# A change to a kernel

A Trainium2 kernel in raw Bass. Each change is traced through the code before it is run; then its result is given, and at the end why.

## The inputs

From the reference program:

~~~python
D_MODEL = 2048
BATCH = 1
SEQ = 256
DEPTH = 1
CHUNK = 64
Q_BLOCK = 128
ROPE_THETA = 10000.0
EPS = 1e-6
MIX_WIDTH = D_MODEL
HEAD_DIM = 128
A_WIDTH = MIX_WIDTH // 2
B_WIDTH = MIX_WIDTH - A_WIDTH
A_HEADS = A_WIDTH // HEAD_DIM
B_HEADS = B_WIDTH // HEAD_DIM
IDX_HEADS = 16
IDX_DIM = 64
TOPK_MAX = 256
SPLITS = (A_WIDTH, A_WIDTH, A_WIDTH, A_WIDTH, IDX_HEADS * IDX_DIM, IDX_DIM, IDX_HEADS,
          B_WIDTH, B_WIDTH, B_WIDTH, B_WIDTH)
N_IN = sum(SPLITS)
GRID_W = 64
N_Q_HEADS = 8
N_KV_HEADS = 2
Q_PER_KV = N_Q_HEADS // N_KV_HEADS
ATTN_W = N_Q_HEADS * HEAD_DIM
KV_W = N_KV_HEADS * HEAD_DIM
HYENA_W = D_MODEL - ATTN_W
HYENA_GROUPS = 8
HYENA_ORDER = 2
SHORT_TAPS = 3
FILTER_EMB = 33
FILTER_HIDDEN = 64
DECAY_TARGET = 1e-2
FAST_DECAY_PCT = 0.3
SLOW_DECAY_PCT = 1.5
IN_W = (HYENA_ORDER + 1) * HYENA_W + ATTN_W + 2 * KV_W + 2 * D_MODEL
D_FF = -(-8 * D_MODEL // (3 * 256)) * 256
_drawn_inputs = setup_inputs
def setup_inputs(seed=0):
    out = dict(first_inputs(seed))
    for name, value in second_inputs(seed + 1).items():
        if name != "x":
            out[name + "_2"] = value
    return out
def setup_inputs(seed=0):
    import zlib
    import numpy as np
    out = dict(_drawn_inputs(seed))
    spreads = {}
    factors = {'ada_b': 3.035,
     'norm_g': 7.099,
     'q_norm_g': 8.0,
     'k_norm_g': 8.0,
     'idx_k_norm_g': 8.0,
     'hgrn_lb_logits': 8.0,
     'hgrn_norm_g': 26.101,
     'b_gate_2': 64.0,
     'hy_conv_b_2': 51.432,
     'flt_b1_2': 64.0,
     'flt_b2_2': 64.0,
     'flt_b3_2': 64.0,
     'flt_freq_2': 64.0,
     'q_norm_g_2': 46.018,
     'k_norm_g_2': 37.933,
     'mix_norm_g_2': 3.631,
     'flt_w1_2': 8.0,
     'flt_w2_2': 8.0,
     'flt_w3_2': 8.0,
     'flt_w4_2': 8.0,
     'ffn_norm_g_2': 8.0}
    for name, (base, spread) in spreads.items():
        noise = np.random.default_rng([zlib.crc32(name.encode()), seed]).standard_normal(out[name].shape)
        drawn = base * np.exp(spread * noise) if base else spread * noise
        out[name] = jnp.asarray(drawn.astype(out[name].dtype))
    for name, factor in factors.items():
        out[name] = (out[name] * factor).astype(out[name].dtype)
    return out
~~~

## The kernel

This version passes the check below. Parts that the changes do not touch are left out, as marked.

~~~python
import itertools
import math
from contextlib import ExitStack
import numpy as np
import concourse.bass as bass
from concourse import mybir
from concourse.alu_op_type import AluOpType as ALU
F32 = mybir.dt.float32
F32R = mybir.dt.float32r
I32 = mybir.dt.int32
ACT = mybir.ActivationFunctionType
AX = mybir.AxisListType
P = 128
SEQ = 256
TT = SEQ // P
D = 2048
KT = D // P
# ... lines 18 to 20 left out
A_W = 1024
# ... lines 22 to 27 left out
R_Q = I_W + IDX_H
R_F, R_I, R_G = R_Q + A_W, R_Q + 2 * A_W, R_Q + 3 * A_W
N_IN = R_G + A_W
# ... lines 31 to 38 left out
EMB, HID = 33, 64
FK = 3
# ... lines 41 to 44 left out
PARTS = CK // HT
HRING = 4
FT_MAIN = 32
NEG = -1.0e30
ADA_GATE = 4
ADA_RING = 6
H1_TURNED = (13, 14, 15)
SPREAD_AT = 12
ADA_AT = (2, 0, 1, 1, 1, 1, 1, 1)
FIRST_CHUNKS_AT = (15, 17, 19, 21)
N_ADA = 3 * D // GW
REPLACED = -3.4e38
MASKED = -3.0e38
PI_1, PI_2, PI_3 = 3.140625, 9.67502593994140625e-4, 1.509957990978376432e-7
ROUND = 12582912.0
SIN_C = (-1.6666666666666666e-1, 8.333333333333333e-3, -1.984126984126984e-4, 2.755731922398589e-6,
         -2.505210838544172e-8, 1.6059043836821613e-10)
ROWS_A = (("norm_g", KT), ("mix_norm_g_2", KT), ("ffn_norm_g_2", KT), ("hy_conv_w_2", 72))
ROWS_B = (("hy_conv_b_2", 24), ("hy_bias_2", 8), ("ada_b", 2 * KT), ("hgrn_norm_g", 1), ("hgrn_lb_logits", 2 * A_W // P))
C_NORM, C_MIX, C_FFN, C_CW, C_CB, C_HB, C_AB, C_HG, C_LB = 0, KT, 2 * KT, 3 * KT, P, P + 24, P + 32, P + 32 + 2 * KT, P + 33 + 2 * KT
IQ_W = (GW + IDX_D + IDX_H) // 2
GROUPS_IN = ([(R_F + GW * q, GW) for q in range(2)] + [(R_Q + GW * q, GW) for q in range(2)]
             + [(R_I + GW * q, GW) for q in range(2)] + [(I_Q + GW + IQ_W, IQ_W), (I_Q + GW, IQ_W), (I_Q, GW)]
             + [(A_Q + GW * q, GW) for q in range(8)]
             + [(R_G + GW * q, GW) for q in range(2)])
IN_F, IN_RQ, IN_RI, IN_S, IN_IQ, IN_Q, IN_K, IN_V, IN_AG, IN_RG = 0, 2, 4, 6, 7, 9, 11, 13, 15, 17
F_AT = 19
D_AT = (25, 29, 33, 40)
TURN_AT = (36, 47)
HEAD_AT = 50
OUT_AT = HEAD_AT + 2 * NH + 5
GATE_AT = [20 + 7 * i // 2 for i in range(4 * ADA_GATE)]
GATE_SUM_AT = 82
INDEX_AT = (86, 90, 104)
QK_AT = 117
K_SCALED_AT = (118, 124)
K_LATE_AT = 121
K_LATE_STEP = 3
AT_AT = 124
MIX_AT = 146
LEAD = 3
STREAMS = ("v", "x1", "x0")
GROUPS_I2 = ([(HY * p + GW * q, GW) for p in (2, 1, 0) for q in range(2)] + [(B_Q + GW * q, GW) for q in range(3)]
# ... lines 88 to 103 stand in the diff
Y_AT = 132
YA_AT = 133
class Gemm:
    chunks = 0
    groups_before = 0
    def __init__(self, sources, k_tiles, groups, columns=None, halved=False):
        self.halved = halved
        self.sources, self.cpg, self.groups, self.columns = sources, k_tiles // CK, groups, columns
        self.parts = PARTS * self.cpg
        self.c0, self.g0 = Gemm.chunks, Gemm.groups_before
        self.n0 = PARTS * self.c0
        Gemm.chunks += self.cpg * groups
        Gemm.groups_before += groups
    def source(self, j):
        v, c0 = self.sources[j % len(self.sources)]
        return v, self.columns[j][0] if self.columns else c0 + GW * (j // len(self.sources))
    def width(self, j):
        return self.columns[j][1] if self.columns else GW
    def part(self, j, n=0):
        if self.halved and j < 2:
            half, rest = divmod(n, self.parts // 2)
            return self.n0 + self.parts * half + self.parts // 2 * j + rest
        return self.n0 + self.parts * j + n
    def last(self, j):
        return self.part(j, self.parts - 1)
    def end(self):
        return self.part(self.groups)
class Spare:
    def __init__(self, work):
        self.work, self.left, self.since, self.over = work, 0.0, 0, False
    def step(self, part, share=1e9):
        self.left = min(self.left + share, max(share, 1.2))
        while not self.over and self.left > 0 and self.since <= part:
            x = next(self.work, None)
            if x is None:
                self.over = True
            elif isinstance(x, int):
                self.since = x
            else:
                self.left -= x
    def rest(self):
        for _ in self.work:
            pass
        self.over = True
def build(nc, a, out):
    Gemm.chunks = Gemm.groups_before = 0
    ctx = ExitStack()
    with ctx:
# ... lines 152 to 156 left out
        qaT = sb("qaT", [P, NH, SEQ], F32, st)
# ... lines 158 to 163 left out
        x_res = sb("x_res", [P, TT, D])
# ... lines 165 to 219 left out
        sb("weights_below", [P, HRING * HT * GW], F32, st)
        sc_pT1 = sb("sc_pT1", [P, 4, TT, P], F32, st)
        st.close()
        st = ExitStack()
        sb("attention_below", [P, HRING * HT * GW], F32, st)
        sc_s = sb("sc_s", [P, 4, SEQ], F32, st)
        sc_p = sb("sc_p", [P, 4, SEQ], F32, st)
        sc_pT = sb("sc_pT", [P, 4, TT, P], F32, st)
        st.close()
        st = ExitStack()
        sb("taps_below", [P, HRING * HT * GW], F32, st)
        hf = sb("hf", [P, TT, HY], F32, st)
        hb = sb("hb", [P, TT, HY], F32, st)
        st.close()
        ring_end = ctx.enter_context(nc.sbuf_tensor("ring_room", [P, 2 * HRING * HT * GW], F32))
        st = ExitStack()
        h_hi = sb("h_hi", [P, KT, SEQ], F32R, st)
        h_lo = sb("h_lo", [P, KT, SEQ], F32R, st)
        st.close()
        st = ExitStack()
        sb("mod_rows_below", [P, KT - 4, SEQ], F32, st)
        mod_rows = sb("mod_rows", [P, 2, GW], F32, st)
        st.close()
        h_room = ctx.enter_context(nc.sbuf_tensor("h_room", [P, 2 * KT * SEQ], F32))
        st = ExitStack()
        raw = sb("raw", [P, RING, CK, GW], F32, st)
        st.close()
        raw_lo = sb("raw_lo", [P, RING, CK, GW], F32R)
        st = ExitStack()
        sb("hbuf_below", [P, TT, D], F32, st)
        rows_a = sb("rows_a", [P, P], F32, st)
        rows_b = sb("rows_b", [P, P], F32, st)
        w1_rows = sb("w1_rows", [EMB, P], F32, st)
        st.close()
        st = ExitStack()
        proj = sb("proj", [P, TT, N_IN], F32, st)
        trig = sb("trig", [P, 2, TT, 96], F32, st)
        gains = sb("gains", [P, 4, HD], F32, st)
        st.close()
        gate_raw = [proj[:, c, A_Q:A_Q + CK * GW].rearrange("p (k n) -> p k n", k=CK) for c in range(2)]
        lb, lb_cols = proj[:, :, I_Q:I_Q + A_W], cols[:, C_LB:C_LB + 2 * A_W // P].rearrange("p (q c) -> p q c", q=2)
        ada_raw = [proj[:, t, c:c + 2 * A_W] for t, c in ((0, R_Q), (0, R_I), (1, R_Q), (1, R_I), (1, A_Q), (1, A_V))]
        kc = proj[:, :, R_F:R_F + A_W]
        lf = ka = proj[:, :, A_G:A_G + A_W]
# ... lines 264 to 272 stand in the diff
        sc_s1 = sc_r
        sc_p1 = proj[:, 1, I_Q:I_Q + A_W].rearrange("p (a n) -> p a n", a=4)
        sel_add = sc_i
        sn_filter = xtmp[:].rearrange("p a n -> p (a n)")[:, 0:5 * P].rearrange("p (a n) -> p a n", a=5)
        st = ExitStack()
        proj_r = sb("proj_r", [P, TT, N_IN], F32R, st)
        st.close()
        lf_hi = proj_r[:, :, I_Q:I_Q + A_W]
        st = ExitStack()
        hbuf = sb("hbuf", [P, TT, D], F32, st)
        st.close()
        st = ExitStack()
        proj2 = sb("proj2", [P, TT, N_IN2], F32, st)
        ax = sb("ax", [P, 2, TT, HD // 2], F32, st)
        gains2 = sb("gains2", [P, 2, HD], F32, st)
        dft = sb("dft", [P, 2, TT, SEQ], F32, st)
        turns2 = sb("turns2", [P, 2, HD], F32, st)
        sq_junk2 = sb("sq_junk2", [P, HD], F32, st)
        st.close()
        st = ExitStack()
        hid_hi = sb("hid_hi", [P, FT_MAIN, SEQ], F32R, st)
        hid_lo = sb("hid_lo", [P, FT_MAIN, SEQ], F32R, st)
        act_t = sb("act_t", [P, 3, TT, GW], F32, st)
        st.close()
        gate_bias_slot = [gate[:, 2 * GW + q * GW:2 * GW + q * GW + GW] for q in range(2)]
        decay = proj2[:, :, B_G:B_G + HY]
        kc_f, ks_f = (proj2[:, :, B_G + (2 + q) * HY:B_G + (3 + q) * HY] for q in range(2))
        z_tok = proj2[:, :, 0:HY]
        x0T = [proj2[:, c // 4, HY + (c % 4) * SEQ:HY + (c % 4) * SEQ + SEQ] for c in range(8)]
        q2T, k2T, v2 = (proj2[:, :, c:] for c in (B_Q, B_K, B_V))
        w4 = gate
        dft_t = gate[:, 0:2 * TT * SEQ].rearrange("p (a t n) -> p a t n", a=2, t=TT)
        merged = proj2[:, :, 0:D]
        y_t = [proj2[:, c // 4, D + (c % 4) * SEQ:D + (c % 4) * SEQ + SEQ] for c in range(8)]
        ps = [ctx.enter_context(nc.psum_tensor(f"ps{i}", [P, TT, GW], F32)) for i in range(2)]
        pm = [ctx.enter_context(nc.psum_tensor(f"pm{i}", [P, GW], F32)) for i in range(4)]
        mod_sums, mod_turns = (ps[1][:, 1], pm[3]), (ps[1][:, 0], pm[3])
        w1v = a["w_in"].rearrange("a (c k p) n -> (a c) p k n", k=CK, p=P)
        w2v = a["w_in_2"].rearrange("a (c k p) n -> (a c) p k n", k=CK, p=P)
        def view(name):
            return a[name].rearrange("a (c k p) n -> (a c) p k n", k=CK, p=P)
        g_in = Gemm([(w1v, 0)], KT, len(GROUPS_IN), GROUPS_IN, halved=True)
        g_o = Gemm([(view("w_out"), 0)], KT, 4)
        g_i2 = Gemm([(w2v, 0)], KT, len(GROUPS_I2), GROUPS_I2)
# ... lines 317 to 346 left out
        def stream(sp, gm, beside=None):
            for j in range(2 if gm.halved else 0, gm.groups):
                for c in range(gm.cpg):
                    load(sp, gm, j, c)
                if beside is not None:
                    beside(j)
        def load(sp, gm, j, c):
            k = gm.part(j, PARTS * c) // PARTS
            if k >= RING:
                sp.wait_ge(mm_done, PARTS * (k + 1 - RING))
            v, o = gm.source(j)
            sp.dma_start(raw[:, k % RING, :, 0:gm.width(j)], v[c][:, :, o:o + gm.width(j)]).then_inc(landed[k % RING], 16)
# ... lines 359 to 375 left out
        def multiply_group(pe, gm, j, stat, before=None, beside=None, rows=False, ns=None):
# ... lines 377 to 416 left out
        def multiply(pe, gm, stat, before=None, beside=None):
            for j in range(gm.groups):
                multiply_group(pe, gm, j, stat, before if j == 0 else None, beside)
        filled = sem("filled")
# ... lines 421 to 427 left out
        def bank(pe, key, reader):
            u = len(order)
            if u == EARLY_UNITS + 1:
                pe.wait_ge(sig("mod_ready"), 2)
# ... lines 432 to 447 left out
        def sig(name):
            if name not in signals:
                signals[name] = sem(name)
            return signals[name]
# ... lines 452 to 465 left out
        def mix_rows_of(u):
            return proj[:, :, (A_Q if u < 4 else R_Q) + 2 * HD * (u % 4):][:, :, 0:2 * HD]
        AT_STEPS = [(t, NH // 2 * half + h) for half in range(2) for t in range(TT) for h in range(NH // 2)]
# ... lines 469 to 476 left out
        def _(pe):
# ... lines 478 to 492 left out
            def turn_vectors():
                pe.wait_ge(sig("rows_in"), 16 * 12)
                pe.wait_ge(sig("rows_clear"), 3)
                for key, t_, n in (("ra", rows_a, P), ("rb", rows_b, P)):
                    nc.tensor.transpose(bank(pe, key, "v")[:, 0:n], t_[:], ident[:]).then_inc(filled, 1)
                nc.tensor.transpose(bank(pe, "w1", "v")[:, 0:EMB], w1_rows[:], ident[0:EMB, 0:EMB]).then_inc(filled, 1)
            pe.wait_ge(sig("c_silu"), 1)
            pe.wait_ge(sig("sums_clear"), 2)
            def sum_rows(i):
                half, k = divmod(i, KT)
                pe.wait_ge(ada_landed[i % ADA_RING], 16 * (i // ADA_RING + 1))
                for q in range(CK):
                    m = mm(mod_sums[half][CHUNK // 2 * q:CHUNK // 2 * q + 1, :], c_sig[:, k:k + 1],
                           ada_raw[i % ADA_RING][:, q * GW:q * GW + GW], start=(k == 0), stop=(k == KT - 1), skip_group_check=True)
                m.then_inc(ada_used, 1)
            def turn_sums(half):
                pe.wait_ge(sig("mod_read"), half + 1)
                for q in range(CK):
                    m = nc.tensor.transpose(mod_turns[half][:, q * P:q * P + P], mod_rows[:, half, q * P:q * P + P], ident[:])
                m.then_inc(sig("mod_turned"), 1)
            for i in range(KT):
# ... lines 514 to 521 left out
                if i in H1_TURNED:
                    pe.wait_ge(sig("h1_rows"), 1)
# ... lines 524 to 565 left out
            def turn_scaled(n):
                for x, (name, src) in enumerate((("qa", qa), ("ka", ka), ("qb", proj[:, :, R_Q:R_Q + A_W]))):
# ... lines 568 to 571 left out
            def inside(h):
                pe.wait_ge(sig("decays"), 16)
                evacuated(pe, g_in, IN_RI + h // 4)
                for q in range(2):
                    b = bank(pe, ("ds", h, q), "v")
                    part = slice(CHUNK * q, CHUNK * q + CHUNK)
                    for t in range(TT - q):
                        m = mm(b[:, t * HD:t * HD + HD], kc[part, t, h * HD:h * HD + HD],
                               proj[part, t, R_I + h * HD:R_I + h * HD + HD])
# ... lines 581 to 589 left out
            def recur(h):
# ... lines 591 to 593 left out
                for t in range(TT):
                    mm(b[:, t * HD:t * HD + HD], at_buf[:, TT * (h % 2) + t], proj[:, t, R_I + h * HD:R_I + h * HD + HD])
# ... lines 596 to 601 left out
            def index():
                for u in range(IDX_H // 4):
                    yield INDEX_AT[0] + u // 2
                    pe.wait_ge(sig("qi_roped"), 1)
                    turn_heads_unit("qi", proj[:, :, I_Q:I_Q + A_W], u, "a")
# ... lines 607 to 630 left out
            def attend_beside():
                for x, (name, c0) in enumerate((("q", A_Q), ("k", A_K))):
                    for u in range(NH // 2 if x == 0 else NH // 4):
                        yield QK_AT + 3 * x + u // 2
                        pe.wait_ge(sig("qk_roped"), x + 1)
                        turn_heads_unit(name, proj[:, :, c0:c0 + A_W], u, "a")
                drained(("k", NH // 4 - 1))
                n = len(AT_STEPS)
                for i in range(n + 6):
                    yield AT_AT + i
                    if 0 <= i - K_LATE_STEP < NH // 4:
                        pe.wait_ge(sig("qk_roped"), 3)
                        turn_heads_unit("k", proj[:, :, A_K:A_K + A_W], NH // 4 + i - K_LATE_STEP, "a")
# ... lines 644 to 655 left out
                    if 0 <= i - 6 < n:
# ... lines 657 to 659 left out
                        for c in range(t + 1):
                            m = mm(b[:, 0:HD], sc_pT1[:, (i - 6) % 4, c], proj[:, c, A_V + h * HD:A_V + h * HD + HD],
# ... lines 662 to 671 left out
            def block_one():
# ... lines 673 to 678 left out
                yield from rows_turned("h2", x_res, H2_PARTS, lambda u: pe.wait_ge(sig("h2_added"), u // 2 + 1))
# ... lines 680 to 694 left out
            for j in range(2):
                for n in range(g_in.parts // 2):
                    for i in itertools.islice(left, ADA_AT[g_in.part(j, n)]):
                        sum_rows(i)
                    if j == 1 and n == 0:
                        pe.wait_ge(sig("mod_ready"), 1)
# ... lines 701 to 715 left out
            def filter_spectrum():
                for n in range(2):
                    yield i2(LAYER_AT[n])
                    pe.wait_ge(sig(f"sin{n + 1}"), 1)
                    mm(bank(pe, ("layer", n), "v")[:, 0:P], w23[:, n], h3T[:]).then_inc(filled, 1)
                for n in range(4):
                    yield i2(TAPS_AT + n)
# ... lines 723 to 726 left out
                    for odd, t in ((1, 0), (0, 1), (0, 0), (1, 1)):
                        part = slice(HID * t, HID * t + HID)
# ... lines 729 to 732 left out
                yield i2(NORM_AT)
# ... lines 734 to 738 left out
                for i in range(8):
                    yield i2(SPEC_AT + i)
# ... lines 741 to 746 left out
            def hyena():
# ... lines 748 to 760 left out
                for i in range(8):
                    yield i2(ZSPEC_AT + i + 2 * (i // 4))
# ... lines 763 to 766 left out
                for c in range(8):
                    yield i2(CONV_AT + c)
# ... lines 769 to 820 left out
            def block_two():
                yield from rows_turned("mg", merged, MG_PARTS, lambda u: pe.wait_ge(sig("merged_rows"), u // 2 + 1))
                yield from rows_turned("h3", x_res, H3_PARTS, lambda u: evacuated(pe, g_o2, u // 2))
# ... lines 824 to 856 left out
        def _(dve):
# ... lines 858 to 868 left out
            def sine(sn, dst, arg, w, cos_w, last):
                n_, m_, r_, r2, q_ = (sn[:, q, 0:w] for q in range(5))
# ... lines 871 to 885 left out
                link(v.tensor_scalar(q_, r2, SIN_C[5], None, ALU.mult))
                yield 1.0
                for c in SIN_C[4::-1]:
                    link(v.scalar_tensor_tensor(q_, q_, c, r2, ALU.add, ALU.mult))
                    yield 0.5
                link(v.tensor_tensor(q_, q_, r_, ALU.mult))
                link(v.tensor_tensor(q_, q_, r_, ALU.add))
# ... lines 893 to 901 left out
                last(v.tensor_tensor(dst, q_, m_, ALU.mult))
# ... lines 903 to 947 left out
            def normalise(name):
# ... lines 949 to 953 left out
                for t in range(TT):
                    link(v.tensor_scalar(hbuf[:, t], x_res[:, t], hs[:, 0, t:t + 1], None, ALU.mult))
# ... lines 956 to 1001 left out
            for t_ in (rows_a, rows_b):
                v.memset(t_[:], 0.0).then_inc(sig("rows_clear"), 1)
# ... lines 1004 to 1012 left out
            v.tensor_copy(w1T[:, 0, 0:EMB], content(dve, "w1", "v")[:, 0:EMB]).then_inc(used["v"], 1)
            drained("w1")
            w_, wh_, wl_ = (w1T[:, q, 0:EMB] for q in range(3))
# ... lines 1016 to 1044 left out
            ki = proj[:, :, I_K:I_K + IDX_D].rearrange("p t (h d) -> p t h d", d=IDX_D)
# ... lines 1046 to 1052 left out
            def modulation(half):
                dve.wait_ge(ada_used, KT * (half + 1))
                v.tensor_copy(mod_rows[:, half], mod_sums[half][:, :]).then_inc(sig("mod_read"), 1)
                dve.wait_ge(sig("mod_turned"), half + 1)
                m, c = (x.rearrange("p (s h q j) -> p s h q j", s=2, h=2, q=2)[:, :, half] for x in (mod_cols[:], cols[:, C_AB:C_AB + 2 * KT]))
                for s_ in range(2):
                    turned = mod_turns[half][:, :].rearrange("p (j q r) -> p q j r", j=CK, q=CK)[:, 2 * s_:2 * s_ + 2, :, 0]
                    link(v.tensor_tensor(m[:, s_], turned, c[:, s_], ALU.add))
                k = slice(KT // 2 * half, KT // 2 * half + KT // 2)
                v.scalar_tensor_tensor(g_col[:, k], mod_cols[:, KT:2 * KT][:, k], 1.0, cols[:, C_NORM:C_NORM + KT][:, k], ALU.add, ALU.mult)\
                 .then_inc(sig("mod_ready"), 1)
                dve.wait_ge(sig("mod_ready"), half + 1)
            for half in range(2):
                modulation(half)
                for n in range(KT // 4 * half, KT // 4 * half + KT // 4):
                    low(dve, g_in, 0, n)
                    low_of_first(n)
                for n in range(KT // 4) if half == 0 else ():
# ... lines 1071 to 1088 left out
            def recurrence():
                for t in range(TT):
                    yield F_AT + 2 * t
                    dve.wait_ge(sig("rf_sig"), 1)
                    f = proj[:, t, R_F:R_F + A_W]
# ... lines 1094 to 1106 left out
                for m, (n, t) in enumerate(((0, 0), (0, 1), (1, 0), (1, 1))):
# ... lines 1108 to 1111 left out
                    qc = proj[:, t, R_Q + n * GW:R_Q + n * GW + GW]
# ... lines 1113 to 1117 left out
                for h in range(NH + 1):
# ... lines 1119 to 1141 left out
                    if h >= 1:
                        yield HEAD_AT + 2 * h + 1 + LEAD
                        b = content(dve, ("oT", h - 1), "v")
                        v.tensor_copy(heads(proj, R_Q)[:, :, h - 1], b[:, 0:TT * HD].rearrange("p (t d) -> p t d", d=HD))\
                         .then_inc(used["v"], 1)
                drained(("oT", NH - 1))
                dve.sem_inc(sig("or_ready"), 1)
# ... lines 1149 to 1191 left out
            def attend_beside():
                n = len(AT_STEPS)
                for i in range(n + 6):
# ... lines 1195 to 1206 left out
                    if i >= 6:
# ... lines 1208 to 1213 left out
                        v.scalar_tensor_tensor(heads(proj, A_Q)[:, t, h], b[:, 0:HD], rs[:, x:x + 1],
                                               heads(proj, A_G)[:, t, h], ALU.mult, ALU.mult).then_inc(used["v"], 1)
# ... lines 1216 to 1218 left out
            def gate_recurrence(n):
                evacuated(dve, g_in, IN_RG + n)
                for t in range(TT):
                    for h in range(4 * n, 4 * n + 4):
                        o = heads(proj, R_Q)[:, t, h]
                        i = v.scalar_tensor_tensor(o, o, ho[:, t, h:h + 1], heads(proj, R_G)[:, t, h], ALU.mult, ALU.mult)
# ... lines 1225 to 1251 left out
            def queries_and_keys():
# ... lines 1253 to 1256 left out
                link(v.tensor_scalar(iw[:], proj[:, :, I_W:I_W + IDX_H], IDX_H ** -0.5, None, ALU.mult))
# ... lines 1258 to 1262 left out
                def turn_queries(h):
                    for t in range(TT):
                        rotate(heads(proj, I_Q, IDX_H, IDX_D)[:, t, h:h + 8], cos_i[:, t], sin_i[:, t])
# ... lines 1266 to 1279 left out
                for x, (c0, j0) in enumerate(((A_Q, IN_Q), (A_K, IN_K))):
                    def turn_half(q):
                        for t in range(TT):
                            rotate_gained(heads(proj, c0)[:, t, 4 * q:4 * q + 4], x, t)
# ... lines 1284 to 1324 left out
            def residual(gm, name, gated):
                def step(j):
                    pair = multiplied(dve, gm, j)
                    o = slice(GW * j, GW * j + GW)
                    x = x_res[:, :, o]
# ... lines 1330 to 1352 left out
            def filter_taps():
                yield i2(SINE_AT[0])
                dve.wait_ge(sig("f_cols_in"), 16 * 8)
                dve.wait_ge(sig("z_used"), EMB // FK)
                yield from hidden_layer(0)
                for n in range(1, 3):
                    yield i2(SINE_AT[n])
                    yield from hidden_layer(n)
                dve.wait_ge(sig("decay_in"), 16)
                for i in range(4 * TT):
                    yield i2(TAPS_AT + i // 2 + LEAD)
# ... lines 1364 to 1369 left out
                yield i2(ABS_AT)
                link(v.memset(hb[0:1, 0], 0.0))
                w4v = w4[:].rearrange("p (t n) -> p t n", t=TT)
                for t in range(TT):
                    v.scalar_tensor_tensor(w4v[:, t], hf[:, t], -1.0, hf[:, t], ALU.mult, ALU.max).then_inc(v_chain, 1)
                    links[0] += 1
                    yield i2(ABS_AT + 3 * t + 1)
                    link(v.scalar_tensor_tensor(decay[:, t], hb[:, t], -1.0, hb[:, t], ALU.mult, ALU.max))
                    yield i2(ABS_AT + 3 * t + 2)
                    link(v.tensor_tensor(decay[:, t], decay[:, t], w4v[:, t], ALU.add))
                    yield i2(ABS_AT + 3 * t + 3)
                link(v.tensor_tensor(decay[:, 0], decay[:, 0], decay[:, 1], ALU.add))
                dve.sem_inc(sig("abs_ready"), 1)
                for t in range(TT):
                    link(v.tensor_tensor(w4v[:, t], hf[:, t], hb[:, t], ALU.subtract))
                    yield i2(ABS_AT + 2 * t + 7)
                    link(v.tensor_tensor(hf[:, t], hf[:, t], hb[:, t], ALU.add))
                    yield i2(ABS_AT + 2 * t + 8)
                    link(v.tensor_copy(hb[:, t], w4v[:, t]))
                dve.sem_inc(sig("taps_ready"), 1)
                yield i2(NORM_AT + LEAD)
# ... lines 1391 to 1394 left out
                for i in range(4):
                    yield i2(SPEC_AT + 2 * i + 1 + LEAD)
# ... lines 1397 to 1408 left out
            def hyena():
# ... lines 1410 to 1453 left out
                for at, step in ((1, lambda: slots(("zspec", 0, 0), hf, 0, 0)), (3, lambda: slots(("zspec", 0, 1), hb, 0, 1)),
# ... lines 1455 to 1458 left out
                    yield i2(ZSPEC_AT + at + LEAD)
                    step()
                for c in range(8):
                    yield i2(CONV_AT + c + LEAD)
# ... lines 1463 to 1641 left out
            for t in range(TT):
# ... lines 1643 to 1646 left out
                x = x_res[:, t, GW * j:GW * j + GW]
                v.tensor_tensor(x, ps[pair_of(g_d, j)][:, t], x, ALU.add).then_inc(sig("last_rows"), 1)
        @block.scalar
        def _(act):
# ... lines 1651 to 1658 left out
            def squares(name, j):
                for t in range(TT):
                    if j or t:
                        act.wait_ge(sig(name + "_sq"), TT * j + t)
                    s.activation(xtmp[:, 0:2].rearrange("p a n -> p (a n)"), x_res[:, t, j * GW:j * GW + GW], ACT.Square,
# ... lines 1664 to 1709 left out
            act.dma_start(w1_rows[:, 0:HID], a["flt_w1_2"][0]).then_inc(sig("rows_in"), 16)
            act.dma_start(w1_rows[:, HID:P], a["flt_w1_2"][0]).then_inc(sig("rows_in"), 16)
            act.wait_ge(sig("rows_clear"), 3)
            for t_, names in ((rows_a, ROWS_A), (rows_b, ROWS_B)):
                o = 0
                for name, n in names:
                    act.dma_start(t_[o:o + n, :], rows(name, n)).then_inc(sig("rows_in"), 16)
                    o += n
            act.dma_start(x_res[:], a["x"].rearrange("a (t p) n -> p (a t) n", p=P)).then_inc(sig("x_in"), 16)
            act.wait_ge(sig("c_in"), 16)
            s.activation(c_sig[:], c_col[:], ACT.Silu).then_inc(sig("c_silu"), 1)
            act.dma_start(inv_f[:], a["inv_f"][0].partition_broadcast(P)).then_inc(sig("rope_in"), 16)
# ... lines 1722 to 1732 left out
            act.wait_ge(sig("mod_ready"), 1)
# ... lines 1734 to 1738 left out
            act.wait_ge(sig("mod_ready"), 2)
# ... lines 1740 to 1742 left out
            for q, name in enumerate(("q_norm_g", "k_norm_g", "idx_k_norm_g", "hgrn_norm_g")):
                w = IDX_D if q == 2 else HD
                act.dma_start(gains[:, q, 0:w], a[name][0].partition_broadcast(P)).then_inc(sig("gains_in"), 16)
# ... lines 1746 to 1751 left out
            def read_in(j):
# ... lines 1753 to 1756 left out
                f = ACT.Sigmoid if j < IN_RQ else ACT.Silu if j < IN_RI or j >= IN_AG else ACT.Copy
                i = s.activation(proj[:, :, o:o + w], pair[:, :, 0:w], f)
                i.then_inc(evac[pair_of(g_in, j)], 1)
                if j == IN_RQ - 1:
                    for q in range(2):
                        evacuated(act, g_in, IN_F + q)
                    act.sem_inc(sig("rf_sig"), 1)
            def recurrence():
                for t in range(TT):
                    yield F_AT + 4 + t
                    act.wait_ge(sig("f_ready"), t + 1)
                    s.activation(lf[:, t], kc[:, t], ACT.Ln).then_inc(sig("lf_ready"), 1)
                    act.wait_ge(sig("lf_ready"), t + 1)
                    act.wait_ge(sig("f_ready"), TT)
                    s.activation(lf_hi[:, t], lf[:, t], ACT.Copy).then_inc(sig("lf_highs"), 1)
                yield D_AT[0] - 1 + LEAD
                b = content(act, "dec", "a")
                s.activation(dec[:].rearrange("p h c -> p (h c)"), b[:, 0:4 * NH], ACT.Exp).then_inc(used["a"], 1)
                for m, (n, t) in enumerate(((0, 0), (0, 1), (1, 0), (1, 1))):
                    if m == 3:
                        yield from heads_turned(0)
                    yield D_AT[m] + LEAD
                    if m:
                        act.wait_ge(sig("scaled"), 4 * m)
                    b = content(act, ("D", t, n, 0), "a")
                    s.activation(decays[0], b[:, :], ACT.Exp).then_inc(sig("decays"), 1)
                    s.activation(decays[1], b[:, :], ACT.Exp, scale=-1.0).then_inc(used["a"], 1)
                    for j in (1, 2):
                        yield D_AT[m] + j + LEAD
                        b = content(act, ("D", t, n, j), "a")
                        s.activation(decays[j + 1], b[:, :], ACT.Exp).then_inc(used["a"], 1)
                    act.wait_ge(used["a"], units[("D", t, n, 2)][2])
                    act.sem_inc(sig("decays"), 3)
                yield from heads_turned(1)
                yield OUT_AT
                act.wait_ge(sig("or_ready"), 1)
                act.dma_start(sc_i[:], a["adm"]).then_inc(sig("adm_in"), 16)
                for t in range(TT):
                    yield OUT_AT + t
                    s.activation(qa[:, t], proj[:, t, R_Q:R_Q + A_W], ACT.Square).then_inc(sig("or_sq"), 1)
                yield OUT_AT + LEAD + 2
                act.wait_ge(sig("or_ms"), 1)
                s.activation(ho[:], ho[:], ACT.Sqrt).then_inc(sig("or_root"), 1)
            def head_unit(name, dst, u):
                b = content(act, (name, u), "a")
                s.activation(dst[:, 2 * u:2 * u + 2].rearrange("p h n -> p (h n)"), b[:, :], ACT.Copy).then_inc(used["a"], 1)
            def heads_turned(n):
                for x, (name, dst) in enumerate((("qa", qaT), ("ka", kaT), ("qb", qbT))):
                    for u in (2 * n, 2 * n + 1):
                        yield TURN_AT[n] + x + LEAD
                        head_unit(name, dst, u)
            def index():
                for u in range(IDX_H // 4):
                    yield INDEX_AT[0] + u // 2 + LEAD
                    head_unit("qi", qiT, u)
                yield INDEX_AT[0] + 2 + LEAD
                b = content(act, ("ki", 0), "a")
                s.activation(kiT[:], b[:, 0:SEQ], ACT.Copy).then_inc(used["a"], 1)
                n = 0
                for t in range(TT):
                    nk = P * (t + 1)
                    for j in range(IDX_H // 2):
                        yield INDEX_AT[1 + t] + j + LEAD
                        b = content(act, ("ix", t, j), "a")
                        if n >= 2:
                            act.wait_ge(sig("relu_used"), n - 1)
                        s.activation(sc_r[:, 2 * (n % 2):2 * (n % 2) + 2, 0:nk],
                                     b[:, :].rearrange("p (r n) -> p r n", r=2)[:, :, 0:nk], ACT.Relu,
                                     scale=IDX_D ** -0.5).then_inc(used["a"], 1)
                        act.wait_ge(used["a"], units[("ix", t, j)][2])
                        act.sem_inc(sig("relu_done"), 1)
                        n += 1
            def attend_beside():
                for x, (name, dst) in enumerate((("q", qT1), ("k", kT1))):
                    for u in range(NH // 2 if x == 0 else NH // 4):
                        yield QK_AT + 3 * x + u // 2 + LEAD
                        head_unit(name, dst, u)
                n = len(AT_STEPS)
                for i in range(n + 2):
                    yield AT_AT + i + LEAD + 1
                    if 0 <= i - (K_LATE_STEP - 1) < NH // 4:
                        head_unit("k", kT1, NH // 4 + i - (K_LATE_STEP - 1))
                    if i < n:
                        act.wait_ge(sig("at1_scores"), i + 1)
                        if i >= 4:
                            turned_by(("at1", "w", i - 4))
                        s.activation(sc_p1[:, i % 4, 0:at_keys(i)], sc_s1[:, i % 4, 0:at_keys(i)], ACT.Exp,
                                     bias=nm[:, i:i + 1], accum_out=rs[:, i:i + 1]).then_inc(sig("at1_weights"), 1)
                    if i >= 2:
                        x = i - 2
                        b = content(act, ("at1", "w", x), "a")
                        if x >= 4:
                            turned_by(("at1", "o", x - 4))
                        s.activation(sc_pT1[:, x % 4].rearrange("p c n -> p (c n)")[:, 0:at_keys(x)], b[:, 0:at_keys(x)],
                                     ACT.Copy).then_inc(used["a"], 1)
            def norms():
                yield g_in.part(IN_S + 2, 1)
                roots("ki", (hn[:, 0:TT],))
                for x, (c0, j0) in enumerate(((A_Q, IN_Q), (A_K, IN_K))):
                    for q in range(2):
                        yield g_in.part(j0 + q + 1, HRING - 1)
                        evacuated(act, g_in, j0 + q)
                        for h in range(4 * q, 4 * q + 4):
                            for t in range(TT):
                                i = s.activation(sq_junk, heads(proj, c0)[:, t, h], ACT.Square,
# ... lines 1862 to 1869 left out
                for h in range(NH):
                    half, r = divmod(h, NH // 2)
                    if r == 0:
                        yield K_SCALED_AT[half]
                        act.wait_ge(sig("k_turned"), half + 1)
                    for t in range(TT):
                        k = heads(proj, A_K)[:, t, h]
# ... lines 1877 to 1879 left out
                    if r == 1:
                        yield K_SCALED_AT[half] + 1
# ... lines 1882 to 1908 left out
            act.dma_start(gains2[:, 0], a["q_norm_g_2"][0].partition_broadcast(P)).then_inc(sig("ax_in"), 16)
            act.dma_start(gains2[:, 1], a["k_norm_g_2"][0].partition_broadcast(P)).then_inc(sig("ax_in"), 16)
# ... lines 1911 to 1934 left out
            def filter_spectrum():
# ... lines 1936 to 1941 left out
                for t in range(TT):
                    act.dma_start(w4[t * HID:t * HID + HID, :], a["flt_w4_2"][0]).then_inc(sig("w4_in"), 16)
                for i in range(4):
                    yield i2(SPEC_AT + 2 * i + LEAD)
# ... lines 1946 to 1952 left out
            def hyena():
# ... lines 1954 to 1959 left out
                for i in range(4):
                    yield i2(ZSPEC_AT + 2 * i + 2 * (i // 2) + LEAD)
# ... lines 1962 to 1964 left out
                yield i2(CONV_AT - 2)
# ... lines 1966 to 2045 left out
                        pair = multiplied(act, g_f, 2 * g)
                        if g == 0:
                            act.wait_ge(sig("h3_scale"), 1)
                        for t in range(TT):
                            i = s.activation(act_t[:, act_slot(g), t], pair[:, t], ACT.Silu, scale=rr[:, 1, t:t + 1])
                            if t == 0:
                                i.then_inc(a_chain, 1)
                                links[0] += 1
                        i.then_inc(evac[pair_of(g_f, 2 * g)], 1)
            for j in range(g_d.groups):
                for n in range(g_d.parts):
                    high(act, g_d, j, n)
                    if j == 0 and n - HRING + 1 in REST_AT:
                        act_highs(main + REST_AT.index(n - HRING + 1))
        @block.sync
        def _(sp):
            ada_v = a["ada_w"][0].rearrange("(p k) n -> p k n", k=KT)
            ada_h = ada_v[:, :, 0:2 * D].rearrange("p k (s h n) -> p k h s n", s=2, h=2)
            for i in range(2 * KT):
                half, k = divmod(i, KT)
                if i >= ADA_RING:
                    sp.wait_ge(ada_used, i - ADA_RING + 1)
                sp.dma_start(ada_raw[i % ADA_RING].rearrange("p (s n) -> p s n", s=2), ada_h[:, k, half]).then_inc(ada_landed[i % ADA_RING], 16)
                if i in FIRST_CHUNKS_AT:
                    x = FIRST_CHUNKS_AT.index(i)
                    load(sp, g_in, x // 2, x % 2)
            for j in range(2):
                for c in (2, 3):
                    load(sp, g_in, j, c)
                if j == 0:
                    sp.dma_start(tri[:], a["tri"]).then_inc(sig("masks_in"), 16)
                    sp.dma_start(causal[:], a["causal"]).then_inc(sig("masks_in"), 16)
                    sp.dma_start(ind[:], a["ind"]).then_inc(sig("masks_in"), 16)
            def beside_in(j):
                if 4 <= j < 8:
                    name = ("flt_b1_2", "flt_b2_2", "flt_b3_2", "flt_freq_2")[j - 4]
                    for hf_ in range(2):
                        sp.dma_start(f_cols[hf_ * HID:hf_ * HID + HID, j - 4:j - 3], a[name].rearrange("a n -> n a"), allow_slow_non_contiguous=True)\
                          .then_inc(sig("f_cols_in"), 16)
                if j in (8, 9):
                    sp.wait_ge(sig("w23_clear"), 1)
                    for hf_ in range(2):
                        r = slice(hf_ * HID, hf_ * HID + HID)
# ... lines 2089 to 2094 stand in the diff
                for g in (j - I2_G,) if j >= I2_G else ():
                    if g >= 2:
                        evacuated(sp, g_i2, j - 2)
                    else:
                        sp.wait_ge(sig("taps_ready"), 1)
                    o = g * GW
                    sp.dma_start(gate_bias_slot[g % 2], a["b_gate_2"][0, o:o + GW].partition_broadcast(P))\
                      .then_inc(sig(f"bias_in{g % 2}"), 16)
            stream(sp, g_o)
            stream(sp, g_i2, beside_i2)
            for gm in (g_b, g_o2, g_f, g_d):
                stream(sp, gm)
            out_rows = out.rearrange("a (t p) n -> p (a t) n", p=P)
            for j in range(g_d.groups):
                o = slice(GW * j, GW * j + GW)
                if j < g_d.groups - 1:
                    evacuated(sp, g_d, j)
                    sp.dma_start(out_rows[:, :, o], x_res[:, :, o]).then_inc(sig("out_written"), 16)
                else:
                    for t in range(TT):
                        sp.wait_ge(sig("last_rows"), t + 1)
                        sp.dma_start(out_rows[:, t, o], x_res[:, t, o]).then_inc(sig("out_written"), 16)
            sp.wait_ge(sig("out_written"), 16 * (g_d.groups + TT - 1))
        @block.gpsimd
        def _(pool):
            g = nc.gpsimd
            def embedding(e):
                for half in range(TT):
                    z = a["z"][half][:, FK * e:FK * e + FK]
                    pool.dma_start(z_k[e % 2][half * HID:half * HID + HID], z.partition_broadcast(HID)).then_inc(sig(f"z_in{e % 2}"), 16)
            def filter_sum(e):
                pool.wait_ge(sig(f"z_in{e % 2}"), 32 * (e // 2 + 1))
                p_, e_, s_, b_, d_, t_, q_ = (f_tmp[:, q] for q in range(7))
                acc = h3T[:]
                for j in range(FK):
                    z_, zh, zl = (z_k[e % 2][:, q, j] for q in range(3))
                    w_, wh, wl = (w1T[:, q, e * FK + j:e * FK + j + 1].to_broadcast([P, P]) for q in range(3))
                    n = 17 * (FK * e + j)
                    for stage in (((p_, z_, w_, ALU.mult), (e_, zh, wh, ALU.mult)),
                                  ((e_, e_, p_, ALU.subtract), (s_, acc, p_, ALU.add), (q_, zl, wh, ALU.mult)),
                                  ((e_, e_, q_, ALU.add), (b_, s_, acc, ALU.subtract)),
                                  ((q_, zh, wl, ALU.mult), (d_, s_, b_, ALU.subtract), (t_, p_, b_, ALU.subtract)),
                                  ((e_, e_, q_, ALU.add), (d_, acc, d_, ALU.subtract)),
                                  ((q_, zl, wl, ALU.mult), (t_, t_, d_, ALU.add)),
                                  ((e_, e_, q_, ALU.add),),
                                  ((t_, t_, e_, ALU.add),),
                                  ((acc, s_, t_, ALU.add),)):
                        for o, x, y, op in stage:
                            g.tensor_tensor(o, x, y, op).then_inc(sig("sum_step"), 1)
                            n += 1
                        pool.wait_ge(sig("sum_step"), n)
                pool.sem_inc(sig("z_used"), 1)
# ... lines 2147 to 2153 stand in the diff
                    embedding(e + 1)
                filter_sum(e)
INPUTS = ["x", "c", "positions", "ada_w", "ada_b", "norm_g", "w_in", "q_norm_g", "k_norm_g", "idx_k_norm_g",
          "hgrn_lb_logits", "hgrn_norm_g", "w_out", "mix_norm_g_2", "w_in_2", "b_gate_2", "hy_conv_w_2", "hy_conv_b_2",
          "flt_w1_2", "flt_b1_2", "flt_w2_2", "flt_b2_2", "flt_w3_2", "flt_b3_2", "flt_w4_2", "flt_freq_2", "hy_bias_2",
          "q_norm_g_2", "k_norm_g_2", "w_br_hyena_2", "w_br_attn_2", "w_out_2", "ffn_norm_g_2", "w_ffn_gate_2",
          "w_ffn_up_2", "w_ffn_down_2"]
GRID_W = 64
ROPE_THETA = 10000.0
def libm_sincos(a):
    y = a.astype(np.float64)
    n = np.rint(y * (2 / np.pi)).astype(int)
    x = y - n * float.fromhex("0x1.921FB54442D18p0")
    x2 = x * x
    sn = x + x * x2 * float.fromhex("-0x1.555545995a603p-3") + x * x2 * x2 * (
        float.fromhex("0x1.1107605230bc4p-7") + x2 * float.fromhex("-0x1.994eb3774cf24p-13"))
    cs = 1 + x2 * float.fromhex("-0x1.ffffffd0c621cp-2") + x2 * x2 * float.fromhex("0x1.55553e1068f19p-5") + x2 * x2 * x2 * (
        float.fromhex("-0x1.6c087e89a359dp-10") + x2 * float.fromhex("0x1.99343027bf8c3p-16"))
    q = n & 3
    sin = np.select([q == 0, q == 1, q == 2], [sn, cs, -sn], -cs)
    cos = np.select([q == 0, q == 1, q == 2], [cs, -sn, -cs], sn)
    return sin.astype(np.float32), cos.astype(np.float32)
def split12(x):
    t = x * np.float32(4097)
    hi = t - (t - x)
    return hi, x - hi
def constants():
    f = np.float32
    pos = np.arange(SEQ, dtype=f)
    t = pos / f(SEQ - 1)
    bands = (EMB - 1) // 2
    s = np.arange(bands, dtype=f) / f(bands - 1)
    fb = f(1e-4) * (1 - s) + f(bands - 1) * s
    fb[-1] = bands - 1
    sin, cos = libm_sincos((f(2.0 * math.pi) * pos / f(SEQ))[:, None] * fb[None, :])
    z = np.concatenate([t[:, None], cos, -sin], axis=1).astype(f)
    z = z.reshape(TT, P, EMB).transpose(0, 2, 1)
    hi, lo = split12(z)
    max_d, min_d = math.log(1e-2) / 0.3, math.log(1e-2) / 1.5
    deltas = np.abs(np.linspace(min_d, max_d, HY)).astype(f)
    inv = [(ROPE_THETA ** (-np.arange(h, dtype=f) / f(h)).astype(np.float64)).astype(f) for h in (HD // 2, IDX_D // 2)]
    ax_inv = (ROPE_THETA ** (-np.arange(0, HD // 2, 2, dtype=f) / f(HD // 2)).astype(np.float64)).astype(f)
    tok = np.arange(SEQ)
    ang = np.concatenate([(tok // GRID_W).astype(f)[:, None] * ax_inv, (tok % GRID_W).astype(f)[:, None] * ax_inv], 1)
    ax_sin, ax_cos = libm_sincos(ang)
# ... lines 2199 to 2236 left out
~~~

## The check

Each version is built for the chip and then run in the instruction-level simulator with its race detector on. The run must end, and the outputs must be finite and agree with the reference within bounds. A version can fail by a data race, a semaphore race, a deadlock, NaN or inf, wrong values, a read of memory that it has not written, or a refusal by the build. The simulator fills memory that was never written with NaN and refuses most reads of bytes that still belong to an earlier tile.

## Change 1, to the kernel above

~~~diff
--- before.py
+++ after.py
@@ -88,16 +88,16 @@
              + [(B_G + GW * q, GW) for q in range(2 * D // GW)])
 PLACE_I2 = [0, GW, HY, HY + GW, 0, GW] + [c for c, _ in GROUPS_I2[6:]]
 I2_V, I2_X1, I2_X0, I2_Q, I2_KV, I2_G = 0, 2, 4, 6, 8, 9
-SINE_AT = (22, 33, 45)
-LAYER_AT = (31, 42)
+SINE_AT = (12, 23, 34)
+LAYER_AT = (20, 31)
 STREAM_AT = ((10, 12, 18, 20), (26, 28, 34, 36), (42, 44, 50, 52))
-TAPS_AT = 54
-ABS_AT = 61
-NORM_AT = 69
-SPEC_AT = 72
+TAPS_AT = 44
+ABS_AT = 51
+NORM_AT = 59
+SPEC_AT = 62
 Z_AT = 56
-ZSPEC_AT = 80
-CONV_AT = 100
+ZSPEC_AT = 72
+CONV_AT = 92
 ROTATE_AT = 72
 QK2_AT = 86
 AT2_AT = 93
@@ -264,9 +264,8 @@
         qa = proj[:, :, R_G:R_G + A_W]
         decays = [proj[:, q // 2, A_V + (q % 2) * GW:A_V + (q % 2) * GW + GW] for q in range(4)]
         sq_junk = proj[:, 1, R_I + 2 * HD:R_I + 3 * HD]
-        z_k = [proj[:, 0, R_F:R_F + 9 * P].rearrange("p (q k n) -> p q k n", q=3, k=FK),
-               proj[:, 1, R_F:R_F + 9 * P].rearrange("p (q k n) -> p q k n", q=3, k=FK)]
-        f_tmp = proj[:, 0, R_F + 9 * P:R_F + 16 * P].rearrange("p (q n) -> p q n", q=7)
+        z_k = [x_res[:, t, 0:9 * P].rearrange("p (q k n) -> p q k n", q=3, k=FK) for t in range(TT)]
+        f_tmp = x_res[:, 0, 9 * P:16 * P].rearrange("p (q n) -> p q n", q=7)
         sc_r = proj[:, 0, I_Q:I_Q + A_W].rearrange("p (a n) -> p a n", a=4)
         sc_w = proj[:, 1, I_Q:I_Q + TT * SEQ].rearrange("p (t n) -> p t n", t=TT)
         top8 = proj[:, 1, I_Q + TT * SEQ:I_Q + TT * SEQ + 8 * TT].rearrange("p (t n) -> p t n", t=TT)
@@ -2089,6 +2088,7 @@
                         sp.dma_start(w23[r, j - 8, r], a[("flt_w2_2", "flt_w3_2")[j - 8]][0]).then_inc(sig("w23_in"), 16)
                 if j == g_in.groups - 1:
                     sp.wait_ge(filled, units[("at1", "s", len(AT_STEPS) - 1)][0] + 1)
+                    sp.wait_ge(sig("z_used"), EMB // FK)
                     sp.dma_start(x_res[:], a["x"].rearrange("a (t p) n -> p (a t) n", p=P)).then_inc(sig("x_again"), 16)
             stream(sp, g_in, beside_in)
             def beside_i2(j):
@@ -2147,7 +2147,8 @@
             pool.wait_ge(sig("w1_split"), 1)
             g.memset(h3T[:], 0.0).then_inc(sig("h3_clear"), 1)
             pool.wait_ge(sig("h3_clear"), 1)
-            pool.wait_ge(sig("or_ready"), 1)
+            pool.wait_ge(sig("h1_rows"), 1)
+            pool.wait_ge(sig("mod_ready"), 2)
             embedding(0)
             for e in range(EMB // FK):
                 if e + 1 < EMB // FK:
~~~

### Trace

1. The diff by hunk.
   - Constants: SINE_AT, LAYER_AT, TAPS_AT, ABS_AT, NORM_AT, SPEC_AT, ZSPEC_AT and CONV_AT move 8 to 11 parts earlier in the second input projection.
   - Views: `z_k` and `f_tmp` leave `proj` columns from R_F and go into `x_res`.
   - SP: `sp.wait_ge(sig("z_used"), EMB // FK)` is added before the second load of `x_res`.
   - Pool: the wait on `or_ready` becomes waits on `h1_rows` >= 1 and `mod_ready` >= 2.

2. Shapes of the new views. `z_k[t]` covers columns 0:1152 of row t, viewed as 3 x 3 x 128. `f_tmp` covers 1152:2048 of row 0, which is 896 = 7 x 128. D is 2048, so both fit and they are disjoint. All are SBUF F32, legal for a Pool `tensor_tensor`. The first reads of `z_` are behind `z_in`. The temporaries p_, e_, s_ and the rest are each written before they are read, and stages sharing bytes are separated by `pool.wait_ge(sig("sum_step"), n)`. Bounds and initial content close.

3. Is the first x still being read when the pool starts? `normalise` reads `x_res[:, t]` and writes `hbuf[:, t]`. PE waits for `h1_rows` at 1 before it turns rows for i = 13, 14, 15. A single value guarding the turned rows fits an increment after both t, though the incrementing line is left out. `squares` reads `x_res` on ACT and produces the scale that `normalise` needs. On the visible lines the reads of the first x precede the signal.

4. `mod_ready` reaches 2 through two ordered increments in `modulation(0)` and `modulation(1)`, the second after DVE's own wait on the first. Waiting for 2 is well defined, and nothing visible makes `modulation` wait for the pool. No cycle arises there.

5. The new SP wait. `filter_sum` increments `z_used` once for each e. EMB // FK = 33 // 3 = 11, so e = 0..10 brings it to exactly 11. Pool needs only `z_in0`, `z_in1`, `sum_step` and its start signals. The pool queues its own z loads and does not depend on SP beyond those. The added wait is satisfiable, and it orders every z access before the reload DMA.

6. The reload raises a question: why does passing code fetch x again? `normalise` does not alter `x_res`. The load is gated by `sp.wait_ge(filled, units[("at1", "s", len(AT_STEPS) - 1)][0] + 1)`, the last attention score product. A score product reads the turned queries and keys, `qT1` and `kT1`. That gate makes sense only if these buffers lie over `x_res`, and so must be finished with before x returns.

7. The allocation supports this. `qaT = sb("qaT", [P, NH, SEQ], F32, st)` is made on a temporary stack just before `x_res`, with six lines left out between. `qaT` takes 8 x 256 x 4 = 8192 bytes per partition. Two such buffers make 16384 bytes, exactly `x_res` at 2 x 2048 x 4. The exact `st.close()` is not printed, so the overlay of `qaT`, `kaT` is an inference. The overlay of the attention pair is forced more strongly by the gate in step 6.

8. Who writes these bytes while the pool works? On ACT, `heads_turned(0)` yields at TURN_AT[0] + x + LEAD = 39, 40, 41. It calls `head_unit(name, dst, u)`, which copies a PSUM bank into `qaT`, then `kaT`, and at 50 to 52 the second halves. Later `attend_beside` writes `qT1` at 120 to 121 and `kT1` from 123. Each `head_unit` waits only through `content(act, (name, u), "a")`, that is, for the PE transpose of its source.

9. Does the PE chain carry a pool dependency? For `q` and `k` the PE waits on `qk_roped`. For `q` that comes from DVE rotation, for `k` from ACT's scaling, which waits on DVE's `k_turned`. DVE's visible wait on `z_used` is in `filter_taps`, after `yield i2(SINE_AT[0])`, in the next projection. SP's new wait guards only the reload DMA. Neither precedes the ACT writes into the turned heads. No printed line therefore orders them after the pool's accesses.

10. Did the old placement need that order? Its z buffers were in `proj` from R_F and started after `or_ready`, once the recurrence had used these columns. They were apart from `qT1` and `kT1`. The move creates the conflict, so no old wait need exist for it.

11. Can the pool finish first by timing? Each e issues 3 x 17 = 51 Pool operations, so 11 rounds issue 561, with nine waited stages for each of the 33 features, plus z loads. The Trainium skill's GPSIMD page puts two-input work near 2.6 cycles per element: 128 elements take about 0.28 us before dispatch. The total is at least about 155 us, starting near part 0. Parts 39 to 52 fall in the first third of the input projection, so actual overlap is likely if `qaT` is there. Even parts 120 on have only timing in their favour, which is not ordering.

12. The reverse damage would be finite garbage: ACT's query data would replace `zh` or `s_`, or Pool products would replace queries. The race comes before any such value reaches an output.

13. Constants. SINE 12, LAYER 20, SINE 23, LAYER 31, SINE 34, TAPS 44 keep producer before consumer. ABS 51, NORM 59, SPEC 62, ZSPEC 72 and CONV 92 keep their order. The last streams at 50 and 52 still precede ZSPEC at 72. The `z_used` value is already reached before this projection, because the x reload now requires it. Full buffer sharing of `xtmp` depends on lines left out.

14. Ranking: the forecast is an unordered Pool or z-DMA access against ACT's writes of turned heads over `x_res`, met in the first projection before any wrong output. The remaining doubt is the unseen allocation and any unseen `z_used` wait.

Verdict before the run: it fails with a data race (chance of passing: 23 in 100).

### Result

The version failed with a data race.

~~~text
RaceCondition: Single-core race (core 0)
WRITE(qaT) without proper synchronization with prior op READ(x_res) which is Pool instruction #117, but this WRITE is only synchronized with Pool instructions through #4.
Prior Instruction I-17902 :  PL TensorTensor wait:S[z_in0]>=64 out=[dt.float32@x_res_set+1152:[[4096, 128], [1, 128]]] in=[dt.float32@x_res_set:[[4096, 128], [1, 128]], dt.float32@w1T_set+6:[[108, 128], [0, 128]]] op=AluOpType.mult  update:S[sum_step]++1
Current Instruction I-14615 : ACT Activation wait:S[filled]>=22 out=[dt.float32@qaT_set:[[2048, 128], [1, 512]]] in=[dt.float32@pm0_set:[[512, 128], [1, 512]], 0, 1, 0] func=ActivationFunctionType.Copy  update:S[used_a]++1
~~~

## Trying a fix

Steps 8 and 9 found this. Pool #117, a filter product reading `x_res` columns 0:128, is the prior access; ACT's copy into `qaT`, waiting only for `filled` at 22, is ordered after Pool #4 alone. ACT therefore needs `z_used` at 11 before its first turned head.

~~~diff
--- before.py
+++ after.py
@@ -1804,4 +1804,6 @@
                     for u in (2 * n, 2 * n + 1):
                         yield TURN_AT[n] + x + LEAD
+                        if x == 0 and u == 0:
+                            act.wait_ge(sig("z_used"), EMB // FK)
                         head_unit(name, dst, u)
             def index():
~~~

The eleventh `z_used` follows Pool's wait for all 561 operations, so every z load and product precedes the turned heads; the later `qT1` and `kT1` copies follow on ACT. Pool needs only early signals and its own loads, so no cycle is visible. ACT may stall there for long. Remaining risks are a left-out write over `x_res` by another engine and a fault hidden in the earlier filter schedule, such as bank order or shared scratch. Chance of passing: 73 in 100.

The patched version passed the check.

The run confirms that the wait closes the reported race and completes in the simulator; the patched version was not run on a chip. "ordered after Pool #4 alone" is false: the message says through #4, so earlier Pool instructions count too. The patch cures the fault by giving up all overlap of Pool's eleven rounds with ACT's turned heads and later ACT work. The earlier schedule constants stand in both runs; the first stopped at the race, so only the patched run shows that they pass.

## Why change 1 failed

The rule, from the message: a write needs a synchronised path from every earlier access of its bytes by another engine. Before the change, the views lay in `proj` and Pool began after `or_ready`, so the turned heads met no Pool access.

The Trainium skill's architecture page says that engines run in parallel and that unsynced access to the same memory is a real hazard, so a chip could be harmed too (not run).

The trace in hindsight. The trace's forecast was right, and steps 8 and 9 decided it. The result settles the doubt of step 7 for `qaT`, whose overlay on `x_res` rested on left-out lines. It does not settle step 6's overlay of `qT1` and `kT1`, nor step 7's for `kaT`; the patched version orders all of these writes after Pool whether or not they share the bytes. Step 11, "Parts 39 to 52 fall in the first third": at 8 parts a group, a count that rests on left-out lines, 19 groups make 152, and a third ends before 51, so parts 51 and 52 lie outside. Its "starting near part 0" is unsupported: `ADA_AT` has entries through part 7, and what `left` holds is not printed. Its 51, 561, nine stages and 155 us recount correctly.

To carry over. When scratch moves into a buffer thought to be idle, list every buffer allocated over the same bytes, and for each later writer find a wait, its own or one earlier on its path, that covers the last scratch access of the bytes it shares, not only the reload of the buffer itself.
